# A change to a kernel

A Trainium2 kernel in raw Bass. Each change is traced through the code before it is run; then its result is given, and at the end why.

## The inputs

From the reference program:

~~~python
D_MODEL = 1024
BATCH = 1
SEQ = 256
DEPTH = 2
GRID_W = 64
CTX_LEN = 256
HEAD_DIM = 64
ROPE_BASE = 10000.0
EPS = 1e-6
NEG_INF = -1e30
Q_BLOCK = 128
MLA_HEADS = 8
MLA_NOPE = 64
MLA_ROPE = 32
MLA_V = 64
MLA_Q_RANK = 256
MLA_KV_RANK = 128
MLA_IN = MLA_Q_RANK + MLA_KV_RANK + MLA_ROPE
NA_HEADS = 8
NA_KR_MAX = 8
NA_KC = 16
NA_CB = 16
NA_KB = 2 * NA_KC
SWA_HEADS = 16
SWA_KV_HEADS = 2
SWA_WINDOW = 128
SWA_BLOCK = 128
D_FF = (-(-8 * D_MODEL // 3) + 255) // 256 * 256
EVEN_IN = MLA_IN + 3 * NA_HEADS * HEAD_DIM
EVEN_OUT = MLA_HEADS * MLA_V + NA_HEADS * HEAD_DIM
ODD_IN = (SWA_HEADS + 2 * SWA_KV_HEADS) * HEAD_DIM
ODD_OUT = SWA_HEADS * HEAD_DIM
N_EVEN = (DEPTH + 1) // 2
N_ODD = DEPTH // 2
GROUP_WIDTH = D_MODEL // 4
N_GROUPS = 5
MIX_WIDTH = N_GROUPS * GROUP_WIDTH
POOL_WINDOWS = (2, 4, 8, 16)
POOL_CH = GROUP_WIDTH // len(POOL_WINDOWS)
CONV_WIDTH = 31
SHORT_CONV_WIDTH = 3
DIFF_HEADS = 4
DIFF_HEAD_DIM = GROUP_WIDTH // (2 * DIFF_HEADS)
MEM_HEADS = 4
def setup_inputs(seed=0):
    out = dict(first_inputs(seed))
    for name, value in second_inputs(seed + 1).items():
        if name != "x":
            out[name + "_2"] = value
    return out
def setup_inputs(seed=0):
    import zlib
    import numpy as np
    out = dict(_drawn_inputs(seed))
    spreads = {}
    factors = {'mla_q_norm': 8.0,
     'mla_kv_norm': 8.0,
     'na_rel_bias': 8.0,
     'swa_sinks': 8.0,
     'conv_ln_g_2': 5.105,
     'conv_ln_b_2': 5.705,
     'diff_qk_norm_2': 6.627,
     'diff_subln_2': 6.081,
     'mem_norm_2': 4.293,
     'mem_qk_norm_2': 3.991,
     'group_norm_2': 2.784,
     'norm_ffn_2': 7.885}
    for name, (base, spread) in spreads.items():
        noise = np.random.default_rng([zlib.crc32(name.encode()), seed]).standard_normal(out[name].shape)
        drawn = base * np.exp(spread * noise) if base else spread * noise
        out[name] = jnp.asarray(drawn.astype(out[name].dtype))
    for name, factor in factors.items():
        out[name] = (out[name] * factor).astype(out[name].dtype)
    return out
~~~

## The kernel

This version passes the check below. Parts that the changes do not touch are left out, as marked.

~~~python
from contextlib import ExitStack, contextmanager
import numpy as np
import concourse.bass as bass
from concourse import mybir
F32 = mybir.dt.float32
F32R = mybir.dt.float32r
U32 = mybir.dt.uint32
ACT = mybir.ActivationFunctionType
ALU = mybir.AluOpType
AX = mybir.AxisListType
P = 128
D = 1024
DC = D // P
LAT = 256
CTX = 256
TOK = LAT + CTX
EPS = 1e-6
NEG = -1e30
# ... lines 19 to 25 stand in the diff
MLA_H = 8
NA_H = 8
SWA_PAIRS = 8
GW = 256
PEER_H = 8
NKEY = 128
TOPK = 16
class Queue:
    def __init__(self, eng, sem):
        self.eng, self.sem, self.n, self.base = eng, sem, 0, 0
    def __call__(self, ins):
        ins.then_inc(self.sem, 1)
        self.n += 1
        return (self.sem, self.base + self.n)
    def wait(self, *tokens):
        for t in tokens:
            if t is not None:
                self.eng.wait_ge(t[0], t[1])
    def last(self):
        return (self.sem, self.base + self.n)
    def begin(self, i, per):
        self.start, self.per, self.i = self.n, per, i
        self.base, self.n = i * per + self.start, 0
    def before(self, k):
        assert self.start + k > self.per, (self.start, k, self.per)
        return (self.sem, self.i * self.per + (self.start - self.per + k))
    def end(self, passes):
        assert self.n == self.per, (self.n, self.per)
        self.base, self.n = 0, self.start + passes * self.per
class Ring:
    AHEAD, READY0, FREED0 = 3, 2, 1
    def __init__(self, nc, raw, hi, lo, sems, total):
        self.nc, self.raw, self.hi, self.lo, self.total = nc, raw, hi, lo, total
        self.loaded, self.rounded, self.ready, self.freed = sems
        self.units = self.taken = self.split_n = 0
        self.base_u = self.base_h = 0
        self.looping = False
    def load(self, src):
        k = self.units
        self.units += 1
        s = k % NSLOT
        m = 2 * (k - NSLOT) + 1
        self.nc.sync.wait_ge(self.ready[m % 4], self.base_h + (m // 4 + 1 + self.READY0))
        width = int(np.prod(src.shape[1:]))
        dst = self.raw[:, s, 0:width]
        if len(src.shape) == 3:
            dst = dst.rearrange("p (c n) -> p c n", c=src.shape[1])
        self.nc.sync.dma_start(dst, src).then_inc(self.loaded[s], 16)
    def split(self):
# ... lines 75 to 81 left out
        self.nc.scalar.wait_ge(self.freed[x], self.base_h + (m // 4 + self.FREED0))
        self.nc.scalar.activation(self.hi[:, x, :], raw, ACT.Copy).then_inc(self.rounded[x], 1)
        self.nc.vector.wait_ge(self.rounded[x], self.base_h + (m // 4 + 1))
        self.nc.vector.tensor_tensor(self.lo[:, x, :], raw, self.hi[:, x, :], ALU.subtract)\
            .then_inc(self.ready[x], 1)
    def take(self):
        m = self.taken
        self.nc.tensor.wait_ge(self.ready[m % 4], self.base_h + (m // 4 + 1 + self.READY0))
        return self.hi[:, m % 4, :], self.lo[:, m % 4, :]
    def free(self, ins):
        m = self.taken
        self.taken += 1
        ins.then_inc(self.freed[m % 4], 1)
# ... lines 95 to 100 stand in the diff
        self.base_u, self.base_h = i * (per // NSLOT), i * (per // 2)
    def end(self, passes):
        assert self.units == self.start + self.per and 2 * self.units == self.taken
        self.units = self.start + passes * self.per
        self.taken = 2 * self.units
        self.split_n = self.taken + self.AHEAD
        self.base_u = self.base_h = 0
        self.looping = False
def build(nc, io, stop=None):
    ctx = ExitStack()
    counter = [0]
    def sem(name):
        return ctx.enter_context(nc.semaphore(name))
    def sb(scope, name, shape, dt=F32):
        counter[0] += 1
        return scope.enter_context(nc.sbuf_tensor(f"{name}_{counter[0]}", shape, dt))
    with ctx:
        pe = Queue(nc.tensor, sem("pe_done"))
        dve = Queue(nc.vector, sem("dve_done"))
        act = Queue(nc.scalar, sem("act_done"))
        pool = Queue(nc.gpsimd, sem("pool_done"))
        queues = (pe, dve, act, pool)
        bank = [ctx.enter_context(nc.psum_tensor(f"bank{b}", [P, 512], F32)) for b in range(8)]
        hT = sb(ctx, "hT", [P, DC, TOK])
        raw = sb(ctx, "raw", [P, NSLOT, SLOT])
# ... lines 126 to 129 left out
        ident, group32, group64, swap8, swap16 = (cmat[:, j, :] for j in range(5))
        gvec = sb(ctx, "gvec", [P, 8 + 2 * 113])
        eps = sb(ctx, "eps", [P, 1])
        stats = sb(ctx, "stats", [P, 2, 20])
        block1 = ctx.enter_context(ExitStack())
        modT = sb(block1, "modT", [P, 96, 2])
        ring = Ring(nc, raw, w_hi, w_lo,
                    [[sem(f"{name}{x}") for x in range(4)] for name in ("loaded", "rounded", "ready", "freed")],
                    2 * UNITS)
        def join():
            for q in queues:
                q.wait(*(o.last() for o in queues if o.n))
        @contextmanager
        def loop(passes, units, **per):
            join()
            used = [(q, per.get(n, 0)) for q, n in ((pe, "pe"), (dve, "dve"), (act, "act"), (pool, "pool"))]
# ... lines 146 to 156 stand in the diff
            for dst, src in pairs:
                nc.scalar.dma_start(dst, src).then_inc(s, 16)
            return (s, 16 * len(pairs))
        got_x = fetch("x", (hT[:], io["h0"]), (cmat[:], io["cmat"]), (gvec[:], io["gvec"]))
        dve(nc.vector.memset(ones[:], 1.0))
        dve(nc.vector.memset(eps[:], EPS))
        for q in queues:
            q.wait(got_x)
        join()
        for x in range(4):
            nc.tensor.matmul(bank[7][:, 0:2], ones[:], ones[:, 0:2], start=True, stop=True).then_inc(ring.freed[x], 1)
            for n in range(ring.READY0):
                at = x * ring.READY0 + n
                nc.vector.memset(stats[:, 0, at:at + 1], 0.0).then_inc(ring.ready[x], 1)
        for x in range(4):
            dve.wait((ring.ready[x], ring.READY0))
        for _ in range(ring.AHEAD):
            ring.split()
        with ExitStack() as scope:
# ... lines 176 to 181 left out
            got = fetch("c", (cT[:], io["cT"]), (modb[:], io["mod_b"]), (pair_sum[:], io["pair_sum"]))
            act.wait(got)
            dve.wait(got)
            t = act(nc.scalar.activation(silu_c[:], cT[:], ACT.Silu))
            act.wait(t)
            t = act(nc.scalar.activation(parts[:, :, 0:2], silu_c[:], ACT.Copy))
            dve.wait(t)
            dve(nc.vector.tensor_tensor(parts[:, :, 2:4], silu_c[:], parts[:, :, 0:2], ALU.subtract))
            for _ in range(8):
                pe.wait(dve.last())
                pe(nc.tensor.matmul(bank[7][:, 0:2], ones[:], ones[:, 0:2], start=True, stop=True))
            with loop(12, 8, pe=8, dve=2, act=2) as i:
                for half in range(2):
# ... lines 195 to 197 left out
                    pe.wait(act.before(half + 1))
                    for c in range(DC):
                        hi, lo = ring.take()
                        nc.tensor.matmul(out[0:4, :], parts[:, c, :], hi, start=(c == 0), stop=False)
                        full = ring.free(nc.tensor.matmul(out[0:4, :], parts[:, c, :], lo, start=False,
                                                          stop=(c == DC - 1)))
                    act.wait(full, pe.before(4 * half + 4))
                    filled = act(nc.scalar.activation(row[:, half, :], out[0:4, :], ACT.Copy))
                    pe.wait(filled, dve.before(half + 1))
# ... lines 207 to 212 left out
                    at = bass.ds(i * 8 + 4 * half, 4)
# ... lines 214 to 224 left out
        def flat(ap):
            return ap.rearrange("p a b -> p (a b)")
# ... lines 227 to 230 left out
        def inv_rms(sets, scope, banks=(7,)):
# ... lines 232 to 238 left out
            read, at, n, spans = [], 0, 0, []
# ... lines 240 to 266 left out
            for (span, width, ng, group, _), t in zip(spans, rooted):
# ... lines 268 to 282 left out
                last = pe(m)
            return out, last
        def scale_rows(dst, src, gain, inv, ready):
            dve.wait(ready)
            return dve(nc.vector.scalar_tensor_tensor(out=dst, in0=src, scalar=gain, in1=inv,
                                                      op0=ALU.mult, op1=ALU.mult))
        def norms(items, banks=(7,)):
            with ExitStack() as scope:
                inv, ready = inv_rms([(src, width, group) for _, src, _, width, group, _ in items], scope, banks)
                jobs = [(dst[c], src[c], gain[c], inv[n], pairs and pairs[c])
                        for n, (dst, src, gain, _, _, pairs) in enumerate(items) for c in range(len(src))]
                rounded = {}
                for n in range(len(jobs) + 2):
                    if n < len(jobs):
                        dst, src, gain, r, pair = jobs[n]
                        t = scale_rows(dst, src, gain, r, ready)
                        if pair is not None:
                            act.wait(t)
                            rounded[n] = act(nc.scalar.activation(pair[0], dst, ACT.Copy))
                    if n - 2 in rounded:
                        dst, _, _, _, pair = jobs[n - 2]
                        dve.wait(rounded[n - 2])
                        dve(nc.vector.tensor_tensor(pair[1], dst, pair[0], ALU.subtract))
                join()
        def columns(gains, n):
            return [gains[:, c:c + 1] for c in range(n)]
        def split_to(pair, src, full):
            hi, lo = pair
            act.wait(full)
            t = act(nc.scalar.activation(hi, src, ACT.Copy))
            dve.wait(t)
            return dve(nc.vector.tensor_tensor(lo, src, hi, ALU.subtract))
        def modulate(l, first, lo, width):
            with ExitStack() as scope:
                tmp = sb(scope, "tmp", [P, DC, width])
# ... lines 318 to 324 left out
                for n_, item in enumerate(work + [None, None]):
                    if item is not None:
                        token[n_] = scaled(*item)
                        c, at, n, v = item
# ... lines 329 to 331 left out
                    if n_ >= 2:
                        c, at, n, v = work[n_ - 2]
# ... lines 334 to 339 left out
        def product(out, cuts, x, width):
            c, total = 0, sum(cuts)
            for n in cuts:
                for part in (min(n, 4), n - 4):
                    assert part > 0
                    hi, lo = ring.take()
                    for j in range(part):
                        w = slice(j * P, (j + 1) * P)
                        x_hi, x_lo = x(c)
                        nc.tensor.matmul(out[:, 0:width], hi[:, w], x_hi, start=(c == 0), stop=False)
                        nc.tensor.matmul(out[:, 0:width], hi[:, w], x_lo, start=False, stop=False)
                        mm = nc.tensor.matmul(out[:, 0:width], lo[:, w], x_hi, start=False, stop=(c == total - 1))
                        c += 1
                    full = ring.free(mm)
            return full
        def load_tile(w, tile, cuts):
            c = 0
            for n in cuts:
                if isinstance(tile, int):
                    src = w[tile, :, c:c + n, :]
                else:
                    src = w[bass.ds(tile, 1), :, c:c + n, :].rearrange("a p c n -> (a p) c n")
                ring.load(src)
                c += n
        def short_projection(w, tiles, cuts, x, width, finish):
            freed = [None] * 4
            for n, t in enumerate(tiles):
                load_tile(w, t, cuts)
                pe.wait(freed[n % 4])
                full = product(bank[n % 4], cuts, x, width)
                freed[n % 4] = finish(t, bank[n % 4], full)
        def residual_projection(w, cuts, x, width, lo, gain):
            segs = [(0, CTX, 1), (CTX, LAT, 0)] if lo == 0 else [(CTX, LAT, 0)]
            ns = len(segs)
            with loop(2, 4 * len(cuts), dve=4 * ns) as i:
                for t in range(4):
                    load_tile(w, i * 4 + t, cuts)
                    pe.wait(dve.before(ns * (t + 1)))
                    full = product(bank[t], cuts, x, width)
                    dve.wait(full)
# ... lines 380 to 388 left out
        def small_products(w, tiles, chunks, x, width, finish):
            freed = [None] * 4
            for t in range(tiles):
                pe.wait(freed[t % 4])
# ... lines 393 to 404 left out
        def rope(x, tiles, width, swap, cos, sin, tmp):
            freed = [None, None]
            for n, t in enumerate(tiles):
                pe.wait(freed[n % 2])
# ... lines 409 to 415 left out
        def attention(groups, span, scale, prob, turned, stats, filler=iter(()), fill=0):
# ... lines 417 to 452 left out
            def weigh(g):
                grp, b = groups[g], g % 2
                dve.wait(act.last())
                if grp["sink"] is not None:
                    t = dve(nc.vector.tensor_tensor(den[:, b, :], den[:, b, :], extra[:, b, :], ALU.add))
                    dve.wait(t)
                t = dve(nc.vector.reciprocal(rec[:, b, :], den[:, b, :]))
                dve.wait(t)
                if grp["combine"] is not None:
                    act.wait(t)
                    firsts = [act(nc.scalar.activation(prob[:, b, r, 0:grp["keys"][r]], prob[:, b, r, 0:grp["keys"][r]],
                                                       ACT.Copy, scale=rec[:, b, r:r + 1])) for r in range(2)]
                    t = dve(nc.vector.tensor_scalar(rec[:, b, 2:4], rec[:, b, 2:4], grp["combine"], None,
                                                    ALU.mult))
                    dve.wait(t)
                    for r in range(2):
                        n = grp["keys"][r]
                        dve.wait(firsts[r])
                        w = dve(nc.vector.scalar_tensor_tensor(
                            out=prob[:, b, r, 0:n], in0=prob[:, b, 2 + r, 0:n],
                            scalar=rec[:, b, 2 + r:3 + r], in1=prob[:, b, r, 0:n],
                            op0=ALU.mult, op1=ALU.add))
                    weighed[g] = [w]
                    return
                act.wait(t)
                out = []
                for r in range(4):
                    n = grp["keys"][r]
                    p = prob[:, b, r, 0:n]
                    if r % 2:
                        out.append(act(nc.scalar.activation(p, p, ACT.Copy, scale=rec[:, b, r:r + 1])))
                    else:
                        out.append(dve(nc.vector.tensor_scalar(p, p, rec[:, b, r:r + 1], None, ALU.mult)))
                weighed[g] = out
            def turn(g, st):
                grp, b = groups[g], g % 2
                rows = 2 if grp["combine"] is not None else 4
# ... lines 490 to 539 left out
        def plain_copy(q, dst, src):
            if q is dve:
                return dve(nc.vector.tensor_copy(dst, src))
            return act(nc.scalar.activation(dst, src, ACT.Copy))
        def evacuate_to(place):
            def finish(t, psum, full):
                dst = place(t)
                q = dve if t % 2 else act
                q.wait(full)
                return plain_copy(q, dst, psum[:, 0:dst.shape[-1]])
            return finish
        def ffn(l, lo, width):
            modulate(l, 3, lo, width)
            with ExitStack() as scope:
# ... lines 554 to 557 left out
                with loop(FC // 2, 4, act=4, dve=4) as i:
                    for t in range(2):
                        ready = []
                        for kind in range(2):
                            load_tile(io[f"w_gate_up{l}"], i * 4 + (2 * t + kind), [DC])
                            pe.wait(dve.before(2 * t + 1))
                            ready.append(product(bank[2 * t + kind], [DC], lambda c: split_a(c, lo, width), width))
                        act.wait(ready[0], dve.before(2 * t + 1))
                        s = act(nc.scalar.activation(gate[:, t, :], bank[2 * t][:, 0:width], ACT.Silu))
                        dve.wait(ready[1], s, dve.before(2 * t + 2))
# ... lines 568 to 573 left out
        def dump(name, ap):
            s = sem("dump")
# ... lines 576 to 578 left out
            act.eng.dma_start(io[name], ap).then_inc(s, 16)
            act.eng.wait_ge(s, 16)
        modulate(0, 0, 0, TOK)
        with ExitStack() as scope:
# ... lines 583 to 587 left out
            with ExitStack() as mla:
# ... lines 589 to 599 left out
                with ExitStack() as up:
# ... lines 601 to 604 left out
                    tmp = sb(up, "tmp", [P, 2, LAT])
# ... lines 606 to 610 left out
                    pe.wait(dve.last(), act.last())
                    for g in range(4):
                        ring.load(io["even_v"][g])
                    for c in range(DC):
                        hi, lo = ring.take()
                        for st in range(4):
                            rows = slice(st * P, (st + 1) * P)
# ... lines 618 to 620 left out
                        full = ring.free(mm)
                    for st in range(4):
                        q = dve if st % 2 else act
                        q.wait(full)
                        plain_copy(q, nav[:, st, :], bank[st][:])
                    for q in queues:
                        q.wait(got, got_up)
# ... lines 628 to 635 left out
                    act.wait(pe.last())
                    plain_copy(act, ckv_row[:].rearrange("p a b -> p (a b)"), bank[6][:])
                    join()
                    freed = [None] * 4
                    for h in range(MLA_H):
                        lo = (h % 2) * HD
                        pe.wait(freed[h % 4])
# ... lines 643 to 686 left out
            with ExitStack() as nas:
# ... lines 688 to 690 left out
                got = fetch("na", (bias[:], io["na_bias"]))
                dve.wait(got)
# ... lines 693 to 721 left out
        with ExitStack() as scope:
# ... lines 723 to 728 left out
            tmp = sb(scope, "tmp", [P, 2, LAT])
# ... lines 730 to 734 left out
            got = fetch("swa", (mask[:], io["swa_mask"]), (trig[:], io["trig64"]),
# ... lines 736 to 740 left out
            for e in queues:
                e.wait(got)
# ... lines 743 to 769 left out
        xT = [hT[:, c, CTX:] for c in range(DC)]
# ... lines 771 to 774 left out
        G_COLS = 113
# ... lines 776 to 779 left out
        def split_x(c):
            return x_hi[:, c, :], x_lo[:, c, :]
# ... lines 782 to 794 left out
        def mixer(l):
            g0 = 8 + l * G_COLS
            def gain(off, n=1):
                return gvec[:, g0 + off:g0 + off + n]
            with ExitStack() as scope:
# ... lines 800 to 822 left out
                got = fetch(f"mixer{l}", (memT[:], io["memT"]), (pool_w[:], io["pool_w"][l]), (conv_pw[:], io["conv_pw"][l]),
                            (inv_count[:], io["inv_count"]), (dist[:], io["dist"]),
                            (flat(lamp[:]), io["lam"][l:l + 1, :].to_broadcast([P, P])))
                for e in queues:
                    e.wait(got)
                with ExitStack() as inner:
                    tmp = sb(inner, "tmp", [P, DC, LAT])
# ... lines 830 to 835 left out
                with loop(4, 4, act=4) as i:
                    for t in range(4):
                        load_tile(w_in, i * 4 + t, [DC])
                        pe.wait(act.before(t + 1))
                        full = product(bank[t], [DC], split_x, LAT)
                        act.wait(full)
# ... lines 842 to 867 left out
                def diff_group(h):
                    lo, half, scale = 32 * h, (h % 2) * HD, 32 ** -0.5
# ... lines 870 to 908 left out
                def branches():
# ... lines 910 to 923 left out
                    yield dve.wait(dve(nc.vector.tensor_tensor(pooled[:], pooled[:], inv_count[:], ALU.mult)))
                    yield pe.wait(dve(nc.vector.tensor_tensor(pooled[:], pooled[:], proj[:, 0:2, :], ALU.subtract)))
# ... lines 926 to 935 left out
                    yield dve.wait(dve(nc.vector.tensor_scalar(gate, gate, 1.0, None, ALU.add)))
                    yield dve.wait(dve(nc.vector.reciprocal(gate, gate)))
# ... lines 938 to 941 left out
                    yield dve.wait(dve(nc.vector.tensor_tensor(pad[:, 1, :, 1:1 + LAT], proj[:, 14:16, :],
                                                               proj[:, 10:12, :], ALU.mult)))
                    yield from depthwise(y[:, 6:8, :], pad[:, 1], g0 + G_SCONV, 3)
                    dve.wait(dve.last())
                    yield dve(nc.vector.tensor_tensor(y[:, 6:8, :], y[:, 6:8, :], proj[:, 12:14, :], ALU.mult))
# ... lines 947 to 951 left out
                join()
# ... lines 953 to 955 left out
                a = act(nc.scalar.activation(work[:, 1, 0, 0:LAT], bank[7][:, 0:LAT], ACT.Copy, scale=1.0 / GW))
                dve.wait(a)
                for c in range(2):
                    dve(nc.vector.tensor_tensor(conv[:, c, :], conv[:, c, :], work[:, 1, 0, 0:LAT], ALU.subtract))
                cs = [conv[:, c, :] for c in range(2)]
                norms([head_norm(y[:, 4:6, :], HD, gain(G_SUB)),
                       (cs, cs, columns(gain(G_LNG, 2), 2), LAT, P, None)], (4, 5))
                dve(nc.vector.tensor_scalar(y[:, 4:6, :], y[:, 4:6, :], 1.0 - lam_init, None, ALU.mult))
                for c in range(2):
                    a = act(nc.scalar.activation(conv[:, c, :], conv[:, c, :], ACT.Silu, bias=gain(G_LNB + c)))
                pe.wait(a)
                small_products(conv_pw, 2, 2, lambda c: conv[:, c, :], LAT, evacuate_to(lambda t: y[:, 2 + t, :]))
                items = []
                for g in range(5):
                    ys = [y[:, 2 * g + c, :] for c in range(2)]
                    items.append((ys, ys, columns(gain(G_GROUP + 2 * g, 2), 2), LAT, P,
                                  [(y_hi[:, 2 * g + c, :], y_lo[:, 2 * g + c, :]) for c in range(2)]))
                norms(items, (0, 1, 2))
# ... lines 974 to 1031 stand in the diff
                         lambda values, index, src, scratch: v.match_replace(scratch, values[:, 0:8], src, -3.0e38),
                         lambda values, index, src, scratch: v.max(values[:, 8:16], scratch),
                         lambda values, index, src, scratch: v.max_index(index[:, 8:16], values[:, 8:16], scratch))
                for step in steps:
# ... lines 1036 to 1106 stand in the diff
            ut, vt = io[f"u{l}"], io[f"v{l}"]
            zero = sb(scope, "zero", [P, P])
            pe.wait(dve(nc.vector.memset(zero[:], 0.0)))
            acc = [bank[2], bank[3], bank[4], bank[5]]
            for b in acc:
                nc.tensor.matmul(b[:], zero[:], hT[:, 0, :], start=True, stop=False, skip_group_check=True)
            def scores(s):
                return product(bank[s], [DC], split_x, LAT)
            def weigh(s, i2, full, read):
# ... lines 1116 to 1122 stand in the diff
            def add_up(s, ready):
                pe.wait(ready)
                for half in range(2):
                    hi, lo = ring.take()
                    for tt in range(2):
                        rows, out = slice(tt * P, (tt + 1) * P), acc[2 * tt + half][:]
                        for w, v in ((wt_hi, hi), (wt_hi, lo), (wt_lo, hi)):
                            m = nc.tensor.matmul(out, w[:, s, rows], v, start=False, stop=False,
                                                 skip_group_check=True)
                    full = ring.free(m)
                return full
# ... lines 1134 to 1152 stand in the diff
            load(vt, NKEY - 1)
            r0 = dve.last()
            f1 = scores(1)
            r1 = weigh(1, NKEY - 1, f1, None)
            add_up(0, r0)
            last = add_up(1, r1)
            act.wait(last)
            dve.wait(last)
            rowbuf = gates[:, 0:8, :].rearrange("p a b -> p (a b)")
            for n in range(4):
                q = act if n % 2 else dve
                plain_copy(q, rowbuf[:, n * 512:(n + 1) * 512], acc[n][:])
            join()
            freed = [None, None]
            for n in range(8):
                pe.wait(freed[n % 2])
                for tt in range(2):
                    m = nc.tensor.transpose(bank[n % 2][:, tt * P:(tt + 1) * P],
                                            rowbuf[:, tt * D + n * P:tt * D + (n + 1) * P], ident)
                dve.wait(pe(m))
                freed[n % 2] = dve(nc.vector.tensor_tensor(xT[n], xT[n], bank[n % 2][:, 0:LAT], ALU.add))
            join()
        for l in range(2):
# ... lines 1176 to 1178 left out
            peer(l)
            if stop == f"peer{l}":
                return dump("dump", hT[:])
        stored = sem("stored")
        nc.sync.wait_ge(dve.sem, dve.n)
        nc.sync.dma_start(io["out"], hT[:, :, CTX:]).then_inc(stored, 16)
# ... lines 1185 to 1190 left out
def _constants():
# ... lines 1192 to 1199 left out
    rows, cols = t // GRID_W, t % GRID_W
# ... lines 1201 to 1217 left out
    return dict(pair_sum=np.stack([np.arange(4) % 2 == v for v in range(2)], 1).astype(f), cmat=np.stack([eye, groups(32), groups(64), swap(8), swap(16)], 1), trig32=trig(32),
                trig64=trig(64), dist=dist, swa_mask=mask, inv_count=inv_count,
                iota=np.broadcast_to(np.arange(P, dtype=f), (P, P)))
# ... lines 1221 to 1291 left out
def kernel(**inputs):
# ... lines 1293 to 1296 left out
    io = {k: nc.dram_tensor(f"in_{k}", v.shape, F32, kind="ExternalInput").ap() for k, v in arrays.items()}
    io["out"] = nc.dram_tensor("out", (P, DC, LAT), F32, kind="ExternalOutput").ap()
# ... lines 1299 to 1302 left out
~~~

## The check

Each version is built for the chip and then run in the instruction-level simulator with its race detector on. The run must end, and the outputs must be finite and agree with the reference within bounds. A version can fail by a data race, a semaphore race, a deadlock, NaN or inf, wrong values, a read of memory that it has not written, or a refusal by the build. The simulator fills memory that was never written with NaN and refuses most reads of bytes that still belong to an earlier tile.

## Change 1, to the kernel above

~~~diff
--- before.py
+++ after.py
@@ -19,7 +19,8 @@
 DFF = 2816
 FC = DFF // P
 NSLOT = 4
-UNITS = 96 + (12 + 4 + 8) + (10 + 8) + 2 * (44 + 24) + 2 * (18 + 2 + 4 + 16 + 16 + 256)
+EARLY = 33
+UNITS = 96 + (12 + 4 + 8) + (10 + 8) + 2 * (44 + 24) + 2 * (18 + 2 + 4 + 16 + 16 + 256 - EARLY)
 SLOT = 1024
 GRID_W = 64
 HD = 64
@@ -95,6 +96,9 @@
         token = (self.freed[m % 4], self.base_h + (m // 4 + 1 + self.FREED0))
         self.split()
         return token
+    def latest(self):
+        m = self.taken - 1
+        return (self.freed[m % 4], self.base_h + (m // 4 + 1 + self.FREED0))
     def begin(self, i, per):
         assert per % NSLOT == 0 and self.split_n == self.taken + self.AHEAD and self.units * 2 == self.taken
         self.start, self.per, self.looping = self.units, per, True
@@ -146,11 +150,13 @@
             with nc.Fori(0, passes) as i:
                 for q, n in used:
                     q.begin(i, n)
-                ring.begin(i, units)
+                if units:
+                    ring.begin(i, units)
                 yield i
             for q, _ in used:
                 q.end(passes)
-            ring.end(passes)
+            if units:
+                ring.end(passes)
             join()
         def fetch(group, *pairs):
             s = sem(f"fetched_{group}")
@@ -974,58 +980,84 @@
                 residual_projection(io[f"w_out{l}"], [5, 5], lambda c: (y_hi[:, c, :], y_lo[:, c, :]), LAT, CTX, None)
         def peer(l):
             g0 = 8 + l * G_COLS
-            with ExitStack() as scope:
-                tmp = sb(scope, "tmp", [P, DC, LAT])
-                norms([([tmp[:, c, :] for c in range(DC)], xT, columns(gvec[:, g0 + G_FFN:g0 + G_FFN + 8], DC),
-                        LAT, P, [split_x(c) for c in range(DC)])])
             with ExitStack() as whole:
                 slots = sb(whole, "slots", [P, 3, LAT])
                 iota = sb(whole, "iota", [P, P])
+                early = sb(whole, "early", [P, EARLY, LAT])
                 with ExitStack() as scope:
-                    qT = sb(scope, "qT", [P, 16, LAT])
-                    subkeys = sb(scope, "subkeys", [P, 16, NKEY])
-                    iota16 = sb(scope, "iota16", [P, TOPK])
-                    got = fetch(f"peer{l}", (subkeys[:], io["subkeys"][l]), (iota[:], io["iota"]))
-                    with loop(4, 4, act=4) as i:
-                        for t in range(4):
-                            load_tile(io[f"w_peer{l}"], i * 4 + t, [DC])
-                            pe.wait(act.before(t + 1))
-                            full = product(bank[t], [DC], split_x, LAT)
-                            act.wait(full)
-                            act(nc.scalar.activation(flat(qT[:, bass.ds(i * 4 + t, 1), :]), bank[t][:, 0:LAT],
-                                                     ACT.Copy))
-                    for e in queues:
-                        e.wait(got)
-                    dve(nc.vector.tensor_copy(iota16[:], iota[:, 0:TOPK]))
-                    for tt in range(2):
-                        with ExitStack() as tile:
-                            route(tile, tt, qT, subkeys, iota16, slots)
-                            join()
-                experts(l, slots, iota, whole)
-        def route(tile, tt, qT, subkeys, iota16, slots):
-            sc = sb(tile, "sc", [P, 16, NKEY])
-            rest = sb(tile, "rest", [P, 16, NKEY])
-            top = sb(tile, "top", [P, 16, TOPK])
-            top_i = sb(tile, "top_i", [P, 16, TOPK], U32)
-            top_f = sb(tile, "top_f", [P, 16, TOPK])
-            cand = sb(tile, "cand", [P, PEER_H, TOPK, TOPK])
-            pick = sb(tile, "pick", [P, PEER_H, TOPK, TOPK])
-            best = sb(tile, "best", [P, PEER_H, TOPK])
-            best_i = sb(tile, "best_i", [P, PEER_H, TOPK], U32)
-            part_i = sb(tile, "part_i", [P, PEER_H, TOPK], U32)
-            part_f = sb(tile, "part_f", [P, PEER_H, TOPK])
-            res = sb(tile, "res", [P, 3, PEER_H, TOPK])
-            small = sb(tile, "small", [P, 2, PEER_H])
+                    xn = sb(scope, "xn", [P, DC, LAT])
+                    sc = sb(scope, "sc", [P, 2, 16, NKEY])
+                    norms([([xn[:, c, :] for c in range(DC)], xT, columns(gvec[:, g0 + G_FFN:g0 + G_FFN + 8], DC),
+                            LAT, P, [split_x(c) for c in range(DC)])])
+                    with ExitStack() as queries:
+                        qT = sb(queries, "qT", [P, 16, LAT])
+                        subkeys = sb(queries, "subkeys", [P, 16, NKEY])
+                        got = fetch(f"peer{l}", (subkeys[:], io["subkeys"][l]), (iota[:], io["iota"]))
+                        with loop(4, 4, act=4) as i:
+                            for t in range(4):
+                                load_tile(io[f"w_peer{l}"], i * 4 + t, [DC])
+                                pe.wait(act.before(t + 1))
+                                full = product(bank[t], [DC], split_x, LAT)
+                                act.wait(full)
+                                act(nc.scalar.activation(flat(qT[:, bass.ds(i * 4 + t, 1), :]), bank[t][:, 0:LAT],
+                                                         ACT.Copy))
+                        for e in queues:
+                            e.wait(got)
+                        for tt in range(2):
+                            for g in range(4):
+                                for j in range(4):
+                                    n = 4 * g + j
+                                    m = nc.tensor.matmul(bank[4 * tt + g][:, j * P:(j + 1) * P],
+                                                         qT[:, n, tt * P:(tt + 1) * P], subkeys[:, n, :],
+                                                         start=True, stop=True)
+                                m = pe(m)
+                                act.wait(m)
+                                plain_copy(act, flat(sc[:, tt, 4 * g:4 * g + 4, :]), bank[4 * tt + g][:])
+                        for n in range(2):
+                            ring.load(io[f"v{l}"][n])
+                        join()
+                    score_early(l, scope, xn, early)
+                    route(scope, sc, iota, slots)
+                    join()
+                experts(l, slots, iota, early, whole)
+        u_loaded = [sem(f"u_loaded{s}") for s in range(3)]
+        def score_early(l, scope, xn, early):
+            u_raw = sb(scope, "u_raw", [P, 3, SLOT])
+            passes = EARLY // 3
+            with nc.Fori(0, passes, engines=(nc.tensor.engine, nc.scalar.engine, nc.sync.engine)) as i:
+                pe.begin(i, 3)
+                act.begin(i, 3)
+                for s in range(3):
+                    nc.sync.wait_ge(*pe.before(s + 1))
+                    nc.sync.dma_start(u_raw[:, s, :], io[f"u{l}"][bass.ds(i * 3 + s, 1)].rearrange(
+                        "a p n -> (a p) n")).then_inc(u_loaded[s], 16)
+                    pe.wait((u_loaded[s], i * 16 + 16 * (l * passes + 1)), act.before(s + 1))
+                    for c in range(DC):
+                        m = nc.tensor.matmul(bank[s][:, 0:LAT], u_raw[:, s, c * P:(c + 1) * P], xn[:, c, :],
+                                             start=(c == 0), stop=(c == DC - 1))
+                    act.wait(pe(m))
+                    act(nc.scalar.activation(flat(early[:, bass.ds(i * 3 + s, 1), :]), bank[s][:, 0:LAT], ACT.Gelu))
+            pe.end(passes)
+            act.end(passes)
+        def route(scope, sc, iota, slots):
+            rest = sb(scope, "rest", [P, 16, NKEY])
+            top = sb(scope, "top", [P, 16, TOPK])
+            top_i = sb(scope, "top_i", [P, 16, TOPK], U32)
+            top_f = sb(scope, "top_f", [P, 16, TOPK])
+            cand = sb(scope, "cand", [P, PEER_H, TOPK, TOPK])
+            pick = sb(scope, "pick", [P, PEER_H, TOPK, TOPK])
+            best = sb(scope, "best", [P, PEER_H, TOPK])
+            best_i = sb(scope, "best_i", [P, PEER_H, TOPK], U32)
+            part_i = sb(scope, "part_i", [P, PEER_H, TOPK], U32)
+            part_f = sb(scope, "part_f", [P, PEER_H, TOPK])
+            res = sb(scope, "res", [P, 2, 3, PEER_H, TOPK])
+            small = sb(scope, "small", [P, 2, 2, PEER_H])
+            full = [P, PEER_H, TOPK, TOPK]
+            places = iota[:, 0:TOPK].unsqueeze(1).unsqueeze(1).to_broadcast(full)
+            halves = top[:].rearrange("p (h j) k -> p h j k", j=2)
+            keys = top_f[:].rearrange("p (h j) k -> p h j k", j=2)
+            wide = rest[:].rearrange("p (h j) k -> p h (j k)", j=2)
             v = nc.vector
-            for g in range(4):
-                for j in range(4):
-                    n = 4 * g + j
-                    m = nc.tensor.matmul(bank[g][:, j * P:(j + 1) * P], qT[:, n, tt * P:(tt + 1) * P],
-                                         subkeys[:, n, :], start=True, stop=True)
-                m = pe(m)
-                act.wait(m)
-                a = plain_copy(act, flat(sc[:, 4 * g:4 * g + 4, :]), bank[g][:])
-            dve.wait(a)
             def top16(lists):
                 steps = (lambda values, index, src, scratch: v.max(values[:, 0:8], src),
                          lambda values, index, src, scratch: v.max_index(index[:, 0:8], values[:, 0:8], src),
@@ -1036,71 +1068,83 @@
                     for item in lists:
                         t = dve(step(*item))
                     dve.wait(t)
-            top16([(top[:, n, :], top_i[:, n, :], sc[:, n, :], rest[:, n, :]) for n in range(16)])
-            t = dve(v.tensor_copy(top_f[:], top_i[:]))
-            dve.wait(t)
-            full = [P, PEER_H, TOPK, TOPK]
-            halves = top[:].rearrange("p (h j) k -> p h j k", j=2)
-            keys = top_f[:].rearrange("p (h j) k -> p h j k", j=2)
-            t = dve(v.tensor_tensor(cand[:], halves[:, :, 0, :].unsqueeze(3).to_broadcast(full),
-                                    halves[:, :, 1, :].unsqueeze(2).to_broadcast(full), ALU.add))
-            dve.wait(t)
-            wide = rest[:].rearrange("p (h j) k -> p h (j k)", j=2)
-            top16([(best[:, h, :], best_i[:, h, :], flat(cand[:, h, :, :]), wide[:, h, :]) for h in range(PEER_H)])
-            t = dve(v.tensor_tensor(res[:, 0], best[:], best[:, :, 0:1].to_broadcast([P, PEER_H, TOPK]), ALU.subtract))
-            act.wait(t)
-            t = act(nc.scalar.activation(res[:, 0], res[:, 0], ACT.Exp))
-            dve.wait(t)
-            t = dve(v.tensor_reduce(small[:, 0, :], res[:, 0], AX.X, ALU.add))
-            dve.wait(t)
-            t = dve(v.reciprocal(small[:, 1, :], small[:, 0, :]))
-            dve.wait(t)
-            dve(v.tensor_tensor(res[:, 0], res[:, 0], small[:, 1, :].unsqueeze(2).to_broadcast([P, PEER_H, TOPK]),
-                                ALU.mult))
-            for j, (op, arg) in enumerate(((ALU.logical_shift_right, 4), (ALU.bitwise_and, 15))):
-                t = dve(v.tensor_scalar(part_i[:], best_i[:], arg, None, op))
-                dve.wait(t)
-                t = dve(v.tensor_copy(part_f[:], part_i[:]))
-                dve.wait(t)
-                t = dve(v.tensor_tensor(pick[:], part_f[:].unsqueeze(3).to_broadcast(full),
-                                        iota16[:].unsqueeze(1).unsqueeze(1).to_broadcast(full), ALU.is_equal))
-                dve.wait(t)
-                t = dve(v.tensor_tensor(pick[:], pick[:], keys[:, :, j, :].unsqueeze(2).to_broadcast(full), ALU.mult))
-                dve.wait(t)
-                t = dve(v.tensor_reduce(res[:, 1 + j], pick[:], AX.X, ALU.add))
-                dve.wait(t)
-            pe.wait(dve.last())
-            for j in range(3):
-                m = nc.tensor.transpose(bank[5][:, j * P:(j + 1) * P], flat(res[:, j]), ident)
-            m = pe(m)
-            dve.wait(m)
-            dve(v.tensor_copy(slots[:, :, tt * P:(tt + 1) * P], bank[5][:, 0:3 * P].rearrange("p (j t) -> p j t", j=3)))
-        def experts(l, slots, iota, scope):
-            gates = sb(scope, "gates", [P, NKEY, LAT])
+            for tt in range(2):
+                dve.wait(dve.last())
+                top16([(top[:, n, :], top_i[:, n, :], sc[:, tt, n, :], rest[:, n, :]) for n in range(16)])
+                dve.wait(dve(v.tensor_copy(top_f[:], top_i[:])))
+                dve.wait(dve(v.tensor_tensor(cand[:], halves[:, :, 0, :].unsqueeze(3).to_broadcast(full),
+                                             halves[:, :, 1, :].unsqueeze(2).to_broadcast(full), ALU.add)))
+                top16([(best[:, h, :], best_i[:, h, :], flat(cand[:, h, :, :]), wide[:, h, :])
+                       for h in range(PEER_H)])
+                dve(v.tensor_tensor(res[:, tt, 0], best[:], best[:, :, 0:1].to_broadcast([P, PEER_H, TOPK]),
+                                    ALU.subtract))
+                for j, (op, arg) in enumerate(((ALU.logical_shift_right, 4), (ALU.bitwise_and, 15))):
+                    dve.wait(dve(v.tensor_scalar(part_i[:], best_i[:], arg, None, op)))
+                    dve.wait(dve(v.tensor_copy(part_f[:], part_i[:])))
+                    dve.wait(dve(v.tensor_tensor(pick[:], part_f[:].unsqueeze(3).to_broadcast(full), places,
+                                                 ALU.is_equal)))
+                    dve.wait(dve(v.tensor_tensor(pick[:], pick[:], keys[:, :, j, :].unsqueeze(2).to_broadcast(full),
+                                                 ALU.mult)))
+                    dve.wait(dve(v.tensor_reduce(res[:, tt, 1 + j], pick[:], AX.X, ALU.add)))
+            act.wait(dve.last())
+            dve.wait(act(nc.scalar.activation(res[:, :, 0], res[:, :, 0], ACT.Exp)))
+            dve.wait(dve(v.tensor_reduce(small[:, 0], res[:, :, 0], AX.X, ALU.add)))
+            dve.wait(dve(v.reciprocal(small[:, 1], small[:, 0])))
+            for tt in range(2):
+                t = dve(v.tensor_tensor(res[:, tt, 0], res[:, tt, 0],
+                                        small[:, 1, tt].unsqueeze(2).to_broadcast([P, PEER_H, TOPK]), ALU.mult))
+            pe.wait(t)
+            for tt in range(2):
+                for j in range(3):
+                    m = nc.tensor.transpose(bank[6 + tt][:, j * P:(j + 1) * P], flat(res[:, tt, j]), ident)
+                dve.wait(pe(m))
+                dve(v.tensor_copy(slots[:, :, tt * P:(tt + 1) * P],
+                                  bank[6 + tt][:, 0:3 * P].rearrange("p (j t) -> p j t", j=3)))
+        def experts(l, slots, iota, early, scope):
+            gates = sb(scope, "gates", [P, NKEY - EARLY, LAT])
             with ExitStack() as onehot:
-                here = sb(onehot, "here", [P, 3, 8])
-                first = sb(onehot, "first", [P, 8, P])
-                second = sb(onehot, "second", [P, 8, P])
-                with loop(LAT // 8, 0, dve=3, pe=2, act=2) as i:
-                    dve.wait(dve.before(3))
-                    seen = dve(nc.vector.tensor_copy(here[:], slots[:, :, bass.ds(i * 8, 8)]))
-                    dve.wait(seen)
-                    for s in range(8):
-                        if s % 4 == 0:
-                            dve.wait(pe.before(s // 4 + 1))
-                        nc.vector.tensor_scalar(first[:, s, :], iota[:], here[:, 1, s:s + 1], None, ALU.is_equal)
-                        made = nc.vector.tensor_scalar(second[:, s, :], iota[:], here[:, 2, s:s + 1],
-                                                       here[:, 0, s:s + 1], ALU.is_equal, ALU.mult)
-                        if s % 4 == 3:
-                            pe.wait(dve(made), act.before(s // 4 + 1))
-                            b = bank[s // 4]
-                            for k in range(s - 3, s + 1):
-                                m = nc.tensor.matmul(b[:, (k % 4) * P:(k % 4 + 1) * P], first[:, k, :],
-                                                     second[:, k, :], start=True, stop=True)
-                            act.wait(pe(m))
-                            act(nc.scalar.activation(
-                                gates[:, :, bass.ds(i * 8 + (s - 3), 4)].rearrange("p k t -> p t k"),
-                                b[:].rearrange("p (t k) -> p t k", t=4), ACT.Copy))
+                here = sb(onehot, "here", [P, 2, 4])
+                first = sb(onehot, "first", [P, 2, 4, P])
+                second = sb(onehot, "second", [P, 2, 4, P])
+                row_no = iota[:].unsqueeze(1).to_broadcast([P, 4, P])
+                with loop(LAT // 16, 0, dve=16, pe=8, act=8) as i:
+                    def rows_of(n):
+                        s, tokens = n % 2, bass.ds(i * 16 + 4 * n, 4)
+                        dve.wait(pe.before(2 * (n + 4) - 2) if n < 2 else later[n - 2])
+                        dve(nc.vector.tensor_copy(here[:, s, :], slots[:, 0, tokens]))
+                        made = [dve(nc.vector.tensor_tensor(
+                            rows[:, s], row_no, slots[:, k, tokens].unsqueeze(2).to_broadcast([P, 4, P]),
+                            ALU.is_equal)) for rows, k in ((second, 2), (first, 1))]
+                        act.wait(made[0])
+                        for k in range(4):
+                            m = nc.scalar.activation(second[:, s, k, :], second[:, s, k, :], ACT.Copy,
+                                                     scale=here[:, s, k:k + 1])
+                        pe.wait(made[1], act(m))
+                        b, w = bank[s][:, 0:4 * EARLY], bank[2 + s][:, 0:4 * (NKEY - EARLY)]
+                        for k in range(4):
+                            m = nc.tensor.matmul(w[:, k * (NKEY - EARLY):(k + 1) * (NKEY - EARLY)],
+                                                 first[:, s, k, :], second[:, s, k, EARLY:], start=True, stop=True)
+                        full = pe(m)
+                        for k in range(4):
+                            m = nc.tensor.matmul(b[:, k * EARLY:(k + 1) * EARLY], first[:, s, k, :],
+                                                 second[:, s, k, 0:EARLY], start=True, stop=True)
+                        later[n] = pe(m)
+                        return tokens, b, full, w
+                    def move(n, tokens, b, full, w):
+                        act.wait(full)
+                        act(nc.scalar.activation(gates[:, :, tokens].rearrange("p k t -> p t k"),
+                                                 w.rearrange("p (t k) -> p t k", t=4), ACT.Copy))
+                        dve.wait(later[n])
+                        e = early[:, :, tokens].rearrange("p k t -> p t k")
+                        dve(nc.vector.tensor_tensor(e, b.rearrange("p (t k) -> p t k", t=4), e, ALU.mult))
+                    later = {}
+                    moving = None
+                    for n in range(4):
+                        group = rows_of(n)
+                        if n > 0:
+                            move(n - 1, *moving)
+                        moving = group
+                    move(3, *moving)
             ge = sb(scope, "ge", [P, 2, LAT])
             wt_hi = sb(scope, "wt_hi", [P, 2, LAT], F32R)
             wt_lo = sb(scope, "wt_lo", [P, 2, LAT], F32R)
@@ -1116,7 +1160,8 @@
                 act.wait(full)
                 g = act(nc.scalar.activation(ge[:, s, :], bank[s][:, 0:LAT], ACT.Gelu))
                 dve.wait(g)
-                at = gates[:, i2, :] if isinstance(i2, int) else flat(gates[:, bass.ds(i2, 1), :])
+                n = i2 - EARLY
+                at = gates[:, n, :] if isinstance(n, int) else flat(gates[:, bass.ds(n, 1), :])
                 g = dve(nc.vector.tensor_tensor(ge[:, s, :], ge[:, s, :], at, ALU.mult))
                 act.wait(read)
                 return split_to((wt_hi[:, s, :], wt_lo[:, s, :]), ge[:, s, :], g)
@@ -1134,19 +1179,35 @@
             def load(src, i2):
                 ring.load(src[i2] if isinstance(i2, int) else
                           src[bass.ds(i2, 1)].rearrange("a p n -> (a p) n"))
-            load(ut, 0)
-            weigh(0, 0, scores(0), None)
-            with loop(NKEY // 2 - 1, 4, act=4, dve=4) as i:
-                load(ut, i * 2 + 1)
-                load(vt, i * 2)
-                load(ut, i * 2 + 2)
-                load(vt, i * 2 + 1)
+            def split_early(s, i2):
+                at = early[:, i2, :] if isinstance(i2, int) else flat(early[:, bass.ds(i2, 1), :])
+                return split_to((wt_hi[:, s, :], wt_lo[:, s, :]), at, ring.latest())
+            def early_tiles(first, n, ready):
+                for t in range(n):
+                    after = split_early((t + 1) % 2, first + (t + 1))
+                    add_up(t % 2, ready)
+                    ready = after
+                return ready
+            early_tiles(0, 2, split_early(0, 0))
+            with loop((EARLY - 5) // 4, 4, act=4, dve=4) as i:
+                for t in range(4):
+                    load(vt, i * 4 + (t + 2))
+                early_tiles(i * 4 + 2, 4, dve.before(4))
+            load(vt, EARLY - 3)
+            load(vt, EARLY - 2)
+            early_tiles(EARLY - 3, 2, dve.last())
+            with loop((NKEY - EARLY) // 2, 4, act=4, dve=4) as i:
+                n = i * 2 + (EARLY - 1)
+                load(ut, n + 1)
+                load(vt, n)
+                load(ut, n + 2)
+                load(vt, n + 1)
                 pe.wait(act.before(1))
                 f1 = scores(1)
-                r1 = weigh(1, i * 2 + 1, f1, None)
+                r1 = weigh(1, n + 1, f1, None)
                 v0 = add_up(0, dve.before(4))
                 f2 = scores(0)
-                r0 = weigh(0, i * 2 + 2, f2, v0)
+                r0 = weigh(0, n + 2, f2, v0)
                 add_up(1, r1)
             load(ut, NKEY - 1)
             load(vt, NKEY - 2)
~~~

### Trace

1. Hunks in order.
- `UNITS` loses 33 ring units per layer; `EARLY = 33`.
- `Ring.latest` returns the freed token of the last taken half.
- `loop` skips `ring.begin/end` when `units` is 0.
- `peer`: new `early`, `xn`, and `sc` for both token tiles; 16 score matmul groups become 8 PE counts over banks 0-7; `v[0]`, `v[1]` are loaded early.
- `score_early`: `u_raw` (3 slots), `u_loaded`, banks 0-2, a Fori on three engines.
- `route`: Vector work for both tiles, one Exp, transposes in banks 6 and 7.
- `experts`: `gates` shrinks to 95 rows; one-hot groups of 4 tokens use banks 0-3.
- `weigh` indexes `i2 - EARLY`; early tiles run before the main loop.

2. Ring count. V tiles: 2 preloaded, 7 passes of 4 (tiles 2-29), then 30 and 31: that is 32 tiles. The main loop has 47 passes. At i=0, n=32: u33, v32, u34, v33. At i=46, n=124: u125, v124, u126, v125. The tail loads u127, v126, v127. U is 33..127 = 95, V is 128, total 223 = 256 - 33. `UNITS` matches. Each ring loop starts with `units*2 == taken`: the first after four halves of v0 and v1. The one-hot loop, where that is false, skips `ring.begin`.

3. Can Sync's new wait on PE deadlock against pending splits? At the end of the w_peer loop, `split_n == taken + 3`, so Scalar and Vector hold waits for halves 0 and 1 of the next unit and half 0 of the following one. Both loads stand ahead: `for n in range(2): ring.load(io[f"v{l}"][n])`. Their own wait is on `ready` of w_peer units four back. Scalar therefore gets through, PE gets its act counts, and Sync's `pe.before` is met. The rest of v1 is split only after early tile 0 frees a half.

4. `u_raw` takes the bytes of the closed `queries` scope, and Sync is outside `join`. Is the first DMA ordered against the qT reads? With stack placement `u_raw` covers 12 KiB, qT rows n=0..11 (1 KiB each). Slot 0 covers n=0..3, whose last reader is tt=1, g=0: the 5th of 8 PE counts. The first trip's `before(1)` is start-2, the 6th. Slot 1 covers n=4..7, last reader the 6th; wait is start-1, the 7th. Slot 2 covers n=8..11, last reader the 7th; wait is start, the 8th. Each slot is covered. The PSUM page of the Trainium skill says matmuls start and complete in program order, so a group's last count covers its four.

5. Score loop by numbers. `u_loaded[s]` target is 16*(i+1) in layer 0 and 16*(11+i+1) in layer 1, against 11 increments of 16 per layer. The next DMA of a slot waits for PE's previous trip in that slot, so only one is in flight per semaphore. Banks 0-2 wait `act.before(s+1)`. i=0 writes early 0..2, i=5 15..17, i=10 30..32: all 33 rows. `pe.end` and `act.end` see 3 each. Vector runs route meanwhile, without PSUM, so no bank is shared.

6. Route. `sc` is written by Scalar and published by `join`. At tt=1 `dve.wait(dve.last())` precedes reuse of `top`, `rest`, `cand`. Each part_i, part_f, pick step has its wait. Exp covers `res[:, :, 0]` after `act.wait(dve.last())`. Reduce gives [P,2,8]. `pe.wait(t)` on the second multiplication's count includes the first. Banks 6 and 7 were drained before `join`. `places` replaces `iota16` with the same 16 numbers; every queue waited `got`.

7. One-hot loop counts per trip: Vector 4*(3+1)=16, PE 8, Scalar 8, as declared. Slot reuse: n=0 waits `before(6)`, group 2's second PE count of the previous trip; n=1 `before(8)`; n=2,3 `later[n-2]`. That PE count follows the Scalar reading of `here`, since `pe.wait(made[1], act(m))`. `made[0]` is `second`, which follows `here` on Vector, so the Scalar scaling reads written bytes.

8. Are banks rewritten before they are read? Group n+2 writes bank 2+s. Scalar's order is move(n), then the scaling of n+2, and PE waits for the latter. Bank s is read by Vector in move(n), before `made[1]` of n+2. Across trips, move(3) is issued before the next rows_of(0). `b` and `w` lie in different banks, so Scalar draining `w` meets no PE write to `b`. Vector takes one PSUM input (`b`) and one SBUF input (`e`). Widths 132 and 380 fp32 fit a bank. Starting each column block separately is harmless, as `first_mm` clears bits, not data, and nothing accumulates there.

9. Early tiles. Slot parity: tile t sits in t%2; tile 32 ends in slot 0, which the main loop's `add_up(0, ...)` expects. Writing tile 3 into slot 1 waits `ring.latest()`, freed by tile 1's add_up. In the loop of 4 units `base_h` rises 2 per trip, matching two freed increments per half slot; the absolute `taken` gives the previous trip's end. `dve.before(4)` at trip 0 is tile 2's lo, at trip 3 tile 14's, at trip 6 tile 26's. After the loop `dve.last()` is tile 30's, and the main loop's first `before(4)` tile 32's.

10. Main loop: `gates` index at i=0 is 0 and 1, at i=46 92 and 93, the tail 94. `scores(1)` waits `act.before(1)`; bank 0's earlier Gelu is covered through the dve wait of `add_up(0, ...)`. Slot 1's rewrite waits `f1`, after `add_up(1)` in PE order. The removed initial `weigh(0, 0, ...)` is replaced by tile 32.

11. Space: gates 97280 + early 33792 = 131072 bytes, exactly the old gates. One-hot: first and second 4096 each as before, here 32 instead of 96. The experts peak does not grow. The route scope's new buffers, about 84 KiB with `early`, `xn`, `sc`, `u_raw`, replace a phase far below that peak. `rowbuf` still has 8 rows.

12. Weighing: no fault met. The riskiest access is the `u_raw` DMA over qT's bytes, closed by `nc.sync.wait_ge(*pe.before(s + 1))` with one count to spare per slot. What remains is the subset-engine Fori and the unseen part of `split`. The forecast is a pass.

Verdict before the run: it passes the check (chance of passing: 86 in 100).

### Result

The version passed the check.

## Why change 1 passed

A near version failed with a data race:

~~~text
PsumBankConflict: PSUM bank conflict (core 0): DVE READ(bank0) and the earlier Activation READ(bank0) both use PSUM bank 0, partitions 0-31, and nothing orders them: the earlier instruction is Activation instruction #1357 and engine DVE is only synchronized with Activation instructions through #1356.
Prior Instruction I-10977 : ACT Activation out=[dt.float32@gates_147_set:R[Activation_tmp_10975][[24320, 128], [1, 4], [256, 95]]] in=[dt.float32@bank0_set+33:[[512, 128], [128, 4], [1, 95]], 0, 1, 0] func=ActivationFunctionType.Copy  update:S[act_done]++1
[cut]
~~~

From that version to this one:

~~~diff
--- before.py
+++ after.py
@@ -1108,8 +1108,8 @@
                 second = sb(onehot, "second", [P, 2, 4, P])
                 row_no = iota[:].unsqueeze(1).to_broadcast([P, 4, P])
-                with loop(LAT // 8, 0, dve=8, pe=2, act=4) as i:
-                    for s in range(2):
-                        tokens = bass.ds(i * 8 + 4 * s, 4)
-                        dve.wait(pe.before(s + 1))
+                with loop(LAT // 16, 0, dve=16, pe=8, act=8) as i:
+                    def rows_of(n):
+                        s, tokens = n % 2, bass.ds(i * 16 + 4 * n, 4)
+                        dve.wait(pe.before(2 * (n + 4) - 2) if n < 2 else later[n - 2])
                         dve(nc.vector.tensor_copy(here[:, s, :], slots[:, 0, tokens]))
                         made = [dve(nc.vector.tensor_tensor(
@@ -1121,17 +1121,29 @@
                                                      scale=here[:, s, k:k + 1])
                         pe.wait(made[1], act(m))
-                        pe.wait(act.before(2 * s + 2), dve.before(4 * s + 4))
-                        b = bank[s]
+                        b, w = bank[s][:, 0:4 * EARLY], bank[2 + s][:, 0:4 * (NKEY - EARLY)]
                         for k in range(4):
-                            m = nc.tensor.matmul(b[:, k * P:(k + 1) * P], first[:, s, k, :], second[:, s, k, :],
-                                                 start=True, stop=True)
-                        m = pe(m)
-                        g = b[:].rearrange("p (t k) -> p t k", t=4)
-                        act.wait(m)
-                        act(nc.scalar.activation(gates[:, :, tokens].rearrange("p k t -> p t k"), g[:, :, EARLY:],
-                                                 ACT.Copy))
-                        dve.wait(m)
+                            m = nc.tensor.matmul(w[:, k * (NKEY - EARLY):(k + 1) * (NKEY - EARLY)],
+                                                 first[:, s, k, :], second[:, s, k, EARLY:], start=True, stop=True)
+                        full = pe(m)
+                        for k in range(4):
+                            m = nc.tensor.matmul(b[:, k * EARLY:(k + 1) * EARLY], first[:, s, k, :],
+                                                 second[:, s, k, 0:EARLY], start=True, stop=True)
+                        later[n] = pe(m)
+                        return tokens, b, full, w
+                    def move(n, tokens, b, full, w):
+                        act.wait(full)
+                        act(nc.scalar.activation(gates[:, :, tokens].rearrange("p k t -> p t k"),
+                                                 w.rearrange("p (t k) -> p t k", t=4), ACT.Copy))
+                        dve.wait(later[n])
                         e = early[:, :, tokens].rearrange("p k t -> p t k")
-                        dve(nc.vector.tensor_tensor(e, g[:, :, 0:EARLY], e, ALU.mult))
+                        dve(nc.vector.tensor_tensor(e, b.rearrange("p (t k) -> p t k", t=4), e, ALU.mult))
+                    later = {}
+                    moving = None
+                    for n in range(4):
+                        group = rows_of(n)
+                        if n > 0:
+                            move(n - 1, *moving)
+                        moving = group
+                    move(3, *moving)
             ge = sb(scope, "ge", [P, 2, LAT])
             wt_hi = sb(scope, "wt_hi", [P, 2, LAT], F32R)
~~~

The place most likely to break was the one-hot loop, where Scalar and Vector both drain what PE made for a group of four tokens. In the near version both read one bank: `g[:, :, EARLY:]` on Scalar and `g[:, :, 0:EARLY]` on Vector, each released only by the same PE count (`act.wait(m)`, `dve.wait(m)`). Nothing ordered the two reads. The message names exactly this pair: the Activation read `bank0_set+33`, 95 columns, and a DVE read of bank 0, with Vector synchronized only through the Activation before it. The rule is on the PSUM skill page: two engines may not access one bank and quadrant at once, two reads and disjoint columns included.

The passing version splits the product over two banks: `b, w = bank[s][:, 0:4 * EARLY], bank[2 + s][:, 0:4 * (NKEY - EARLY)]`. Scalar reads only `w`, Vector only `b`, so the pair no longer meets. PE's refill two groups on is held by `pe.wait(made[1], act(m))`: Scalar's move(n) precedes its scaling of group n+2 and Vector's multiply of group n precedes `made[1]` of n+2, in each engine's queue order.

On a chip. No chip run of this version is shown, and a pass in the simulator leaves that open.

The trace in hindsight. The forecast was right. Step 8 decided it: "Scalar's order is move(n), then the scaling of n+2" and separate banks for `b` and `w`. Two numbers are false. Step 1 says "16 score matmul groups become 8 PE counts": both tiles together have 32 score matmuls in 8 groups of four, and they gave 8 PE counts before the change too, over banks 0-3 twice. Step 11 says "about 84 KiB with `early`, `xn`, `sc`, `u_raw`". Recounted in bytes: these four are 33792 + 8192 + 16384 + 12288 = 70656; `rest`, `cand` and `pick` add 8192 each, the rest of route 8320, so 103552 in all, about 101 KiB. It stays below the 128 KiB of `gates` plus `early` in `experts`, so the conclusion stands. Step 4 rests on stack placement, and step 3 on a partly unseen `split`; the pass settles, in the simulator, both doubts and the Fori on three engines.

To carry over. When two engines each drain part of one matmul result, check that their parts lie in different PSUM banks or quadrants or that a wait orders the reads; disjoint columns of one bank and quadrant still collide.
